# A change to a kernel

A Trainium2 kernel in Tile. Each change is traced through the code before it is run; then its result is given, and at the end why.

## The reference

~~~python
import math
import jax, jax.numpy as jnp
from jax import lax
import numpy as np
D_MODEL = 1024
BATCH = 1
SEQ = 1024
DEPTH = 2
N_A_LAYERS = DEPTH // 2
N_B_LAYERS = DEPTH - N_A_LAYERS
GLA_HEADS = 4
GLA_DK = D_MODEL // 2
GLA_DV = D_MODEL
GLA_HK = GLA_DK // GLA_HEADS
GLA_HV = GLA_DV // GLA_HEADS
GLA_GATE_RANK = 16
GLA_GATE_NORM = 16.0
GLA_CHUNK = 64
DIFF_HEADS = 8
DIFF_HD = D_MODEL // (2 * DIFF_HEADS)
DIFF_VD = 2 * DIFF_HD
DIFF_QK = DIFF_HEADS * 2 * DIFF_HD
DIFF_V = DIFF_HEADS * DIFF_VD
Q_BLOCK = 128
ROPE_THETA = 10000.0
D_FF = 2816
CONV_WIDTH = 3
EPS = 1e-6
kernel_name = 'yoco_gla_diffattn_convffn'
def rmsnorm(x, w):
    xf = x.astype(jnp.float32)
    y = xf * lax.rsqrt(jnp.mean(xf * xf, axis=-1, keepdims=True) + EPS)
    return (y * w.astype(jnp.float32)).astype(x.dtype)
def rope_tables(seq):
    pos = jnp.arange(seq, dtype=jnp.float32)
    inv = ROPE_THETA ** (-jnp.arange(0, DIFF_HD, 2, dtype=jnp.float32) / DIFF_HD)
    f = pos[:, None] * inv[None, :]
    emb = jnp.concatenate([f, f], axis=-1)
    return jnp.cos(emb), jnp.sin(emb)
def apply_rope(x, cos, sin):
    c = cos[None, :, None, None, :]
    s = sin[None, :, None, None, :]
    x1, x2 = jnp.split(x, 2, axis=-1)
    rot = jnp.concatenate([-x2, x1], axis=-1)
    return (x.astype(jnp.float32) * c + rot.astype(jnp.float32) * s).astype(x.dtype)
def gla_mix(h, w_qkvg, w_gk1, w_gk2, b_gk, onorm_w, w_o):
    B, S, _ = h.shape
    C = GLA_CHUNK
    N = S // C
    proj = h @ w_qkvg
    q, k, v, g = jnp.split(proj, [GLA_DK, 2 * GLA_DK, 2 * GLA_DK + GLA_DV], axis=-1)
    gk = jax.nn.log_sigmoid(((h @ w_gk1) @ w_gk2 + b_gk).astype(jnp.float32)) / GLA_GATE_NORM
    def heads_k(t):
        return t.astype(jnp.float32).reshape(B, N, C, GLA_HEADS, GLA_HK).transpose(0, 3, 1, 2, 4)
    q = heads_k(q) * (GLA_HK ** -0.5)
    k = heads_k(k)
    gk = heads_k(gk)
    v = v.astype(jnp.float32).reshape(B, N, C, GLA_HEADS, GLA_HV).transpose(0, 3, 1, 2, 4)
    b = jnp.cumsum(gk, axis=3)
    b_last = b[:, :, :, -1:, :]
    q_in = q * jnp.exp(b)
    k_in = k * jnp.exp(-b)
    k_end = k * jnp.exp(b_last - b)
    causal = jnp.tril(jnp.ones((C, C), dtype=bool))
    scores = jnp.einsum('bhncd,bhnjd->bhncj', q_in, k_in)
    scores = jnp.where(causal, scores, 0.0)
    o_intra = jnp.einsum('bhncj,bhnje->bhnce', scores, v)
    contrib = jnp.einsum('bhncd,bhnce->bhnde', k_end, v)
    decay = jnp.exp(b_last[:, :, :, 0, :])
    def step(state, inp):
        d, c = inp
        return d[..., None] * state + c, state
    init = jnp.zeros((B, GLA_HEADS, GLA_HK, GLA_HV), jnp.float32)
    _, s_prev = lax.scan(step, init, (jnp.moveaxis(decay, 2, 0), jnp.moveaxis(contrib, 2, 0)))
    s_prev = jnp.moveaxis(s_prev, 0, 2)
    o_inter = jnp.einsum('bhncd,bhnde->bhnce', q_in, s_prev)
    o = (o_intra + o_inter).transpose(0, 2, 3, 1, 4).reshape(B, S, GLA_HEADS, GLA_HV)
    o = rmsnorm(o.astype(h.dtype), onorm_w).reshape(B, S, GLA_DV)
    o = o * jax.nn.silu(g)
    return o @ w_o
def shared_kv(h, kv_norm_w, w_kv, cos, sin):
    B, S, _ = h.shape
    kv = rmsnorm(h, kv_norm_w) @ w_kv
    k, v = jnp.split(kv, [DIFF_QK], axis=-1)
    k = apply_rope(k.reshape(B, S, DIFF_HEADS, 2, DIFF_HD), cos, sin)
    v = v.reshape(B, S, DIFF_HEADS, DIFF_VD)
    return k, v
def diff_attn(h, k_sh, v_sh, w_q, lam_p, subln_w, w_o, lam_init, cos, sin):
    B, S, _ = h.shape
    q = apply_rope((h @ w_q).reshape(B, S, DIFF_HEADS, 2, DIFF_HD), cos, sin)
    lp = lam_p.astype(jnp.float32)
    lam = jnp.exp(jnp.sum(lp[0] * lp[1])) - jnp.exp(jnp.sum(lp[2] * lp[3])) + lam_init
    nqb = S // Q_BLOCK
    qb = jnp.moveaxis(q.reshape(B, nqb, Q_BLOCK, DIFF_HEADS, 2, DIFF_HD), 1, 0)
    kpos = jnp.arange(S)
    scale = DIFF_HD ** -0.5
    def block(args):
        qblk, i = args
        s = jnp.einsum('bqhcd,bkhcd->bhcqk', qblk, k_sh).astype(jnp.float32) * scale
        qpos = i * Q_BLOCK + jnp.arange(Q_BLOCK)
        mask = kpos[None, :] <= qpos[:, None]
        s = jnp.where(mask[None, None, None], s, -jnp.inf)
        p = jax.nn.softmax(s, axis=-1)
        a = p[:, :, 0] - lam * p[:, :, 1]
        return jnp.einsum('bhqk,bkhe->bqhe', a.astype(v_sh.dtype), v_sh)
    o = lax.map(block, (qb, jnp.arange(nqb)))
    o = jnp.moveaxis(o, 0, 1).reshape(B, S, DIFF_HEADS, DIFF_VD)
    o = rmsnorm(o, subln_w) * (1.0 - lam_init)
    return o.reshape(B, S, DIFF_V) @ w_o
def conv_ffn(h, w_in, conv_w, conv_b, w_out):
    S = h.shape[1]
    u = h @ w_in
    up = jnp.pad(u, ((0, 0), (CONV_WIDTH - 1, 0), (0, 0)))
    c = sum(up[:, j:j + S, :] * conv_w[j] for j in range(CONV_WIDTH)) + conv_b
    a, g = jnp.split(c, 2, axis=-1)
    return (jax.nn.silu(g) * a) @ w_out
def setup_inputs(seed: int = 0) -> dict:
    key = jax.random.key(seed)
    ks = jax.random.split(key, 24)
    def nrm(k, shape, scale):
        return jax.random.normal(k, shape, jnp.float32) * scale
    def gain(k, shape):
        return 1.0 + 0.02 * jax.random.normal(k, shape, jnp.float32)
    D = D_MODEL
    return {
        'x': nrm(ks[0], (BATCH, SEQ, D), 1.0),
        'attn_norm_w': gain(ks[1], (DEPTH, D)),
        'ffn_norm_w': gain(ks[2], (DEPTH, D)),
        'gla_w_qkvg': nrm(ks[3], (N_A_LAYERS, D, 2 * GLA_DK + 2 * GLA_DV), D ** -0.5),
        'gla_w_gk1': nrm(ks[4], (N_A_LAYERS, D, GLA_GATE_RANK), D ** -0.5),
        'gla_w_gk2': nrm(ks[5], (N_A_LAYERS, GLA_GATE_RANK, GLA_DK), GLA_GATE_RANK ** -0.5),
        'gla_b_gk': nrm(ks[6], (N_A_LAYERS, GLA_DK), 0.1),
        'gla_onorm_w': gain(ks[7], (N_A_LAYERS, GLA_HV)),
        'gla_w_o': nrm(ks[8], (N_A_LAYERS, GLA_DV, D), GLA_DV ** -0.5),
        'kv_norm_w': gain(ks[9], (D,)),
        'w_kv': nrm(ks[10], (D, DIFF_QK + DIFF_V), D ** -0.5),
        'diff_w_q': nrm(ks[11], (N_B_LAYERS, D, DIFF_QK), D ** -0.5),
        'diff_lambda': nrm(ks[12], (N_B_LAYERS, 4, DIFF_HD), 0.1),
        'diff_subln_w': gain(ks[13], (N_B_LAYERS, DIFF_VD)),
        'diff_w_o': nrm(ks[14], (N_B_LAYERS, DIFF_V, D), DIFF_V ** -0.5),
        'ffn_w_in': nrm(ks[15], (DEPTH, D, 2 * D_FF), D ** -0.5),
        'ffn_conv_w': nrm(ks[16], (DEPTH, CONV_WIDTH, 2 * D_FF), CONV_WIDTH ** -0.5),
        'ffn_conv_b': nrm(ks[17], (DEPTH, 2 * D_FF), 0.02),
        'ffn_w_out': nrm(ks[18], (DEPTH, D_FF, D), D_FF ** -0.5),
        'final_norm_w': gain(ks[19], (D,)),
    }
def reference(x, attn_norm_w, ffn_norm_w, gla_w_qkvg, gla_w_gk1, gla_w_gk2, gla_b_gk, gla_onorm_w, gla_w_o,
              kv_norm_w, w_kv, diff_w_q, diff_lambda, diff_subln_w, diff_w_o,
              ffn_w_in, ffn_conv_w, ffn_conv_b, ffn_w_out, final_norm_w):
    S = x.shape[1]
    cos, sin = rope_tables(S)
    h = x
    k_sh = None
    v_sh = None
    for l in range(DEPTH):
        if l == N_A_LAYERS:
            k_sh, v_sh = shared_kv(h, kv_norm_w, w_kv, cos, sin)
        a_in = rmsnorm(h, attn_norm_w[l])
        if l < N_A_LAYERS:
            h = h + gla_mix(a_in, gla_w_qkvg[l], gla_w_gk1[l], gla_w_gk2[l], gla_b_gk[l], gla_onorm_w[l], gla_w_o[l])
        else:
            j = l - N_A_LAYERS
            lam_init = 0.8 - 0.6 * math.exp(-0.3 * l)
            h = h + diff_attn(a_in, k_sh, v_sh, diff_w_q[j], diff_lambda[j], diff_subln_w[j], diff_w_o[j], lam_init, cos, sin)
        h = h + conv_ffn(rmsnorm(h, ffn_norm_w[l]), ffn_w_in[l], ffn_conv_w[l], ffn_conv_b[l], ffn_w_out[l])
    return rmsnorm(h, final_norm_w)
_drawn_inputs = setup_inputs
def setup_inputs(seed=0):
    import zlib
    import numpy as np
    out = dict(_drawn_inputs(seed))
    spreads = {}
    factors = {'ffn_norm_w': 2.716,
     'gla_onorm_w': 3.798,
     'kv_norm_w': 3.954,
     'diff_subln_w': 5.78,
     'final_norm_w': 2.83}
    for name, (base, spread) in spreads.items():
        noise = np.random.default_rng([zlib.crc32(name.encode()), seed]).standard_normal(out[name].shape)
        drawn = base * np.exp(spread * noise) if base else spread * noise
        out[name] = __import__('jax').numpy.asarray(drawn.astype(out[name].dtype))
    for name, factor in factors.items():
        out[name] = (out[name] * factor).astype(out[name].dtype)
    return out
~~~

## The kernel

This version passes the check below. Parts that the changes do not touch are left out, as marked.

~~~python
import math
from collections import deque
from contextlib import ExitStack
import concourse.bass as bass
import concourse.tile as tile
from concourse import mybir
from concourse._compat import with_exitstack
F32 = mybir.dt.float32
F32R = mybir.dt.float32r
BF16 = mybir.dt.bfloat16
AF = mybir.ActivationFunctionType
ALU = mybir.AluOpType
AX = mybir.AxisListType
P = 128
S = 1024
D = 1024
ND = D // P
NB = S // P
HALF = 512
# ... lines 20 to 25 stand in the diff
DORD = (0, 4, 1, 5, 2, 6, 3, 7)
T256 = 7
WIN = 4
LASTF = 4
EX = 2
SK = 1
PF = (4, 4)
CV = (2, 3, 4, 5)
# ... lines 34 to 39 left out
def trunk(
    ctx: ExitStack,
    tc: tile.TileContext,
    xT: bass.AP,
    gains: bass.AP,
    gk1: bass.AP,
    gk2: bass.AP,
    bgk: bass.AP,
    onorm: bass.AP,
    w_gla: bass.AP,
    w_go: bass.AP,
    w_in: bass.AP,
    conv: bass.AP,
    w_out: bass.AP,
    w_v: bass.AP,
    w_k: bass.AP,
    w_q: bass.AP,
    lam_p: bass.AP,
    subln: bass.AP,
    w_do: bass.AP,
    cos_t: bass.AP,
    sin_t: bass.AP,
    ident_t: bass.AP,
    maskb_t: bass.AP,
    out: bass.AP,
):
    nc = tc.nc
    PE, ACT, DVE, POOL = nc.tensor, nc.scalar, nc.vector, nc.gpsimd
# ... lines 68 to 74 stand in the diff
        count[0] += 1
        return f"{s}_{count[0]}"
    def U(name, dt=F32):
        return up.tile([P, 1026], dt, tag="u", name=uid(name))[:, 0:1024]
    def rawtile(name):
# ... lines 80 to 85 stand in the diff
        eng.tensor_tensor(out=o, in0=a, in1=b, op=op)
    def stt(eng, o, a, s, b, op0, op1):
        eng.scalar_tensor_tensor(out=o, in0=a, scalar=s, in1=b, op0=op0, op1=op1)
    def lo_of(eng, lo, x, hi, scale=1.0):
        stt(eng, lo, x, scale, hi.bitcast(F32), ALU.mult, ALU.subtract)
    ctx.enter_context(tc.manual_schedule(engines={PE.engine, ACT.engine, nc.sync.engine}))
    ACT.preload_act_table_set("natural_log_exp_and_others")
    gains_sb = const.tile([P, 6, ND], F32, name="gains_sb")
# ... lines 94 to 103 left out
    for hd in range(GH):
# ... lines 105 to 118 left out
    for hh in range(AH):
        plan.append((w_k[hh], (G_KV, 0, 8)))
        plan.append((w_q[hh], (G_ATTN1, 0, 8)))
# ... lines 122 to 124 left out
    loaded, ready = deque(), deque()
    nxt, pair, held = [0], [], [False]
    LOADS, AHEAD, WENG = 3, 2, DVE
    def emit_load():
# ... lines 129 to 131 left out
        for src in srcs:
            raws.append(rawtile("raw"))
            nc.sync.dma_start(raws[-1], src)
        loaded.append((raws, g))
    def emit_split(eng=None):
        eng = eng or WENG
# ... lines 138 to 142 left out
        raws, g = loaded.popleft()
# ... lines 144 to 147 left out
        raw, = raws
        hi = U("wh", F32R)
        lo = U("wl", F32R)
        if g is not None:
            gi, k0, nk = g
            rv = raw.rearrange("p (k n) -> p k n", k=nk)
            gb = gains_sb[:, gi, k0:k0 + nk].unsqueeze(2).broadcast_to([P, nk, 1024 // nk])
            tt(eng, rv, rv, gb, ALU.mult)
        ACT.activation(hi, raw, AF.Copy)
        if eng is POOL:
            tt(POOL, lo, raw, hi.bitcast(F32), ALU.subtract)
        else:
            lo_of(DVE, lo, raw, hi)
        ready.append((hi, lo))
    def halves(x, name, eng=None):
        t = U(name, F32R)
        ACT.activation(t[:, H(0)], x, AF.Copy)
        if eng is POOL:
            tt(POOL, t[:, H(1)], x, t[:, H(0)].bitcast(F32), ALU.subtract)
        else:
            lo_of(DVE, t[:, H(1)], x, t[:, H(0)])
        return t
    def sums(ra, rg):
        tmp = U("wt")
        a11, a12, a21, a22 = ra[:, H(0)], ra[:, H(1)], rg[:, H(0)], rg[:, H(1)]
        s1, s2 = tmp[:, H(0)], tmp[:, H(1)]
# ... lines 174 to 177 left out
    def pieces(ra, rg):
        a11, a12, s3, a22, s1, s2 = sums(ra, rg)
# ... lines 180 to 194 left out
        for a11, a12, s3, a22, s1, s2 in xs:
# ... lines 196 to 204 left out
    def prefetch(n, eng=None):
# ... lines 206 to 215 left out
    def proj_half(w, X, hf, ps=None, ks=range(ND)):
# ... lines 217 to 228 left out
    def rsqrt_begin(ssq_ps, n, width, eps=None):
        m = sm.tile([P, NB], F32, tag="rs_m", name=uid("rs_m"))[:, 0:width]
        y0 = sm.tile([P, NB], F32, tag="rs_y", name=uid("rs_y"))[:, 0:width]
        if eps is None:
            DVE.tensor_scalar(out=m, in0=ssq_ps, scalar1=1.0 / n, scalar2=EPS, op0=ALU.mult, op1=ALU.add)
        else:
            stt(DVE, m, ssq_ps, 1.0 / n, eps, ALU.mult, ALU.add)
        tt(POOL, y0, m, nhalf[:, 0:width], ALU.pow)
        return m, y0
    def rsqrt_end(y, width, m, y0):
        t = sm.tile([P, NB], F32, tag="rs_t", name=uid("rs_t"))[:, 0:width]
        tt(DVE, t, m, y0, ALU.mult)
        tt(DVE, t, t, y0, ALU.mult)
        DVE.tensor_scalar(out=t, in0=t, scalar1=-0.5, scalar2=1.5, op0=ALU.mult, op1=ALU.add)
        tt(DVE, y, y0, t, ALU.mult)
    def bcast_rows(col8, sl):
        ps = PS("rb")
        for i, b in enumerate(range(sl.start // P, sl.stop // P)):
            PE.matmul(ps[:, i * P:(i + 1) * P], col8[:, b:b + 1].broadcast_to([P, P]), ident, start=True, stop=True)
        return ps
    def split(x, scale=1.0, eng=DVE):
        xh = U("xh", F32R)
        xl = U("xl", F32R)
        ACT.activation(xh, x, AF.Copy, scale=scale)
        if eng is POOL:
            tt(POOL, xl, x, xh.bitcast(F32), ALU.subtract)
        else:
            lo_of(DVE, xl, x, xh, scale)
        return xh, xl
    class Norm:
        pool_adds = ND - 1
        def __init__(self, g=None, want_split=True):
            self.X, self.n, self.g, self.want = [], 0, g, want_split
        def add(self, x):
            d = self.n
            self.n += 1
            if self.want:
                self.X.append(split(x, scale=1.0 if self.g is None else gain(self.g, d)))
            if d == 0:
                self.acc = U("ssq")
                tt(POOL, self.acc, x, x, ALU.mult)
# ... lines 270 to 273 left out
        def finish1(self):
            st = PS("st")
            for b in range(NB):
                PE.matmul(st[:, b:b + 1], self.acc[:, b * P:(b + 1) * P], ones[:, 0:1], start=True, stop=True)
            self.rtok = sm.tile([P, NB], F32, tag="rtok", name=uid("rtok"), bufs=2)
            rsqrt_small(self.rtok, st[:, 0:NB], D, NB)
# ... lines 280 to 283 left out
    class Wide:
        def __init__(self, g, hs):
            self.g, self.hs, self.x = g, hs, {}
            self.acc = U("ssq")
            self.rtok = sm.tile([P, NB], F32, tag="rtok", name=uid("rtok"), bufs=2)
            self.f = {q: [] for q in ("11", "21", "22", "t1", "t2", "t3", "t4")}
        def add(self, d, hf, x):
# ... lines 291 to 295 left out
            else:
                sq = U("sq")[:, 0:HALF]
                ACT.activation(sq, b, AF.Square)
                tt(DVE, a, a, sq, ALU.add)
        def begin(self, hf):
            st = PS("st")
            for b in range(4 * hf, 4 * hf + 4):
                PE.matmul(st[:, b:b + 1], self.acc[:, b * P:(b + 1) * P], ones[:, 0:1], start=True, stop=True)
            self.rs = rsqrt_begin(st[:, 4 * hf:4 * hf + 4], D, 4)
        def end(self, hf):
            rsqrt_end(self.rtok[:, 4 * hf:4 * hf + 4], 4, *self.rs)
            self.ps = bcast_rows(self.rtok, H(hf))
        def scaled(self, d, hf):
            x = self.x[d][:, H(hf)]
            stt(DVE, x, x, gain(self.g, d), self.ps, ALU.mult, ALU.mult)
            return x
        def factor0(self, d):
            self.f["11" if d < ND // 2 else "21"].append(halves(self.scaled(d, 0), "xp"))
        def factors1(self):
            f, n = self.f, ND // 2
            a1, a2 = ([self.x[q * n + d][:, H(0)] for d in range(n)] for q in range(2))
            b2 = [self.scaled(n + d, 1) for d in range(n)]
            for d in range(n):
                f["22"].append(halves(b2[d], "xp"))
# ... lines 320 to 332 stand in the diff
            self.x.clear()
    class Late:
        def __init__(self, g, hs):
            self.g, self.hs, self.X, self.begun, self.ps = g, hs, [None] * ND, set(), {}
            self.acc = U("ssq")
            self.rtok = sm.tile([P, NB], F32, tag="rtok", name=uid("rtok"), bufs=2)
            self.rbc = U("rbc")
        def add(self, d, sl, x):
# ... lines 341 to 350 left out
            if self.X[d] is None:
                self.X[d] = (U("xh", F32R), U("xl", F32R)) if self.g is None else U("hg")
            t = self.X[d]
            if self.g is None:
                ACT.activation(t[0][:, sl], x, AF.Copy)
                lo_of(DVE, t[1][:, sl], x, t[0][:, sl])
            else:
                ACT.activation(t[:, sl], x, AF.Copy, scale=gain(self.g, d))
# ... lines 359 to 361 left out
        def begin(self, sl):
            st = PS("st")
            b0, b1 = sl.start // P, sl.stop // P
            for b in range(b0, b1):
                PE.matmul(st[:, b:b + 1], self.acc[:, b * P:(b + 1) * P], ones[:, 0:1], start=True, stop=True)
            self.rs = rsqrt_begin(st[:, b0:b1], D, b1 - b0)
        def end(self, sl):
            b0, b1 = sl.start // P, sl.stop // P
            rsqrt_end(self.rtok[:, b0:b1], b1 - b0, *self.rs)
        def spread(self, sl):
# ... lines 372 to 375 left out
            ACT.activation(self.rbc[:, sl], ps, AF.Copy)
            for q in range(0, sl.stop - sl.start, 256):
                self.ps[sl.start + q] = ps[:, q:q + 256]
        def finish2(self, sl):
            self.spread(sl)
            if self.g is not None:
                for q in range(sl.start, sl.stop, 256):
                    self.write(slice(q, q + 256), range(ND), (2, 5))
        def write(self, sl, ds, pool):
            for d in ds:
# ... lines 386 to 388 left out
                if d in pool:
                    tt(POOL, o, self.X[d][:, sl], self.rbc[:, sl], ALU.mult)
                else:
                    tt(DVE, o, self.X[d][:, sl], self.ps[sl.start], ALU.mult)
                if d % 2 == 1:
                    nc.sync.dma_start(out.rearrange("d p t -> p d t")[:, d - 1:d + 1, sl], self.o)
    hs = [[dram.tile([P, S], F32, name=f"hs{l}_{d}") for d in range(ND)] for l in range(2)]
    td = [[dram.tile([P, 7, 2, HALF], F32, name=f"td{l}_{j}") for j in range((NF // 2 + 1) // 2)] for l in range(2)]
    nm = Norm(G_ATTN0)
    X = nm.X
    tps, qps = [PS("pf"), PS("pf")], [PS("pf"), PS("pf")]
    AHEAD, LOADS = 0, 0
    for d in range(ND):
# ... lines 402 to 406 left out
        for hf in range(2):
            if d == 0:
                proj_half(ws, X, hf, tps[hf], [d])
                continue
            for j, x in enumerate(X[d]):
                PE.matmul(tps[hf], wg[:, d], x[:, H(hf)], start=False, stop=(d == ND - 1 and j == 1))
# ... lines 413 to 439 left out
    class Decay:
        def __init__(self, hd):
            self.hd = hd
        def gate(self):
            bias = bgk_sb[:, self.hd:self.hd + 1]
# ... lines 445 to 528 left out
            sg = sm.tile([P, GV], F32, tag="t256", name=uid("sg"), bufs=T256)
# ... lines 530 to 563 left out
                s = sm.tile([P, GV], F32, tag="t256", name=uid("state"), bufs=T256)
# ... lines 565 to 571 left out
            junk = sm.tile([P, GV], F32, tag="t256", name=uid("junk"), bufs=T256)
# ... lines 573 to 599 left out
    def gate_rank():
# ... lines 601 to 603 left out
        ACT.activation(T, tf, AF.Copy)
# ... lines 605 to 612 left out
    for hd in range(GH):
# ... lines 614 to 632 left out
    def og_load(k):
        t = rawtile("ogr")
        nc.sync.dma_start(t, od[k // 2][:, k % 2])
        O.append(split(t))
    for k in range(OGP):
        after(GH - 1, 12 - OGP + k, og_load, k)
    def run_side(u):
        for f, a in side.pop(u, ()):
            f(*a)
    for hd in range(GH):
        begin(hd)
        for u in range(12):
            if u < 2:
                hds[hd].q(u)
            elif u < 4:
# ... lines 648 to 651 left out
    del X
    nf = Wide(G_FFN0, hs[0])
    wos = [take() for _ in range(4)]
    pss = [PS("wo") for _ in range(4)]
# ... lines 656 to 662 left out
    for e in range(2):
        oh, ol = U("oh", F32R), U("ol", F32R)
        for j in range(2):
            src = prev.og[j][:, H(e)]
            ACT.activation(oh[:, H(j)], src, AF.Copy)
            lo_of(DVE, ol[:, H(j)], src, oh[:, H(j)])
        O.append((oh, ol))
    hx = []
    for hf in range(2):
        for d in range(ND):
# ... lines 673 to 675 left out
                if d >= 4:
                    wos.append(take())
            elif d == ND - 1:
                prefetch(PF[0])
            t = hx[d]
            ps = proj_half(wos[d], O, hf, *((pss[d], range(ND - 2, ND)) if hf == 0 and d < 4 else ()))
            tt(DVE, t[:, H(hf)], ps, t[:, H(hf)], ALU.add)
# ... lines 683 to 695 stand in the diff
    def ffn(l, nm, g):
        nonlocal AHEAD
        nonlocal LOADS
        F = nm.f
        FS = ("11", "t2", "21", "t3", "t1", "t4", "22")
        up_tiles = {}
        def mid(i, n, o):
            ua, ug = up_tiles[i]
            a1, a2, g1, g2 = (t[:, 2 + q * HALF:2 + (q + 1) * HALF] for t in (ua, ug) for q in range(2))
            if i < 2:
                if n == 0:
                    ACT.activation(g1, o, AF.Copy)
                elif n == 2:
                    tt(DVE, a1, o, g1, ALU.add)
                elif n == 6:
                    ACT.activation(a2, o, AF.Copy)
                elif n == 4:
                    ACT.activation(g2, o, AF.Copy)
                    tt(DVE, a2, o, a2, ALU.add)
                elif n == 1:
                    tt(DVE, g1, o, g1, ALU.add)
                    tt(POOL, a2, a2, g1, ALU.add)
                elif n == 3:
# ... lines 719 to 723 left out
            if n == 0:
                ACT.activation(a1, o, AF.Copy)
            elif n == 1:
                tt(DVE, a2, o, a1, ALU.add)
            elif n == 2:
                tt(DVE, a1, o, a1, ALU.add)
            elif n == 3:
                tt(DVE, g1, o, a2, ALU.add)
            elif n == 4:
                tt(DVE, g2, o, g1, ALU.add)
                tt(DVE, a2, o, a2, ALU.add)
            elif n == 5:
# ... lines 736 to 738 left out
        def product(i, n):
            if n == 0:
                ut = [up.tile([P, 1026], F32, tag="u", name=uid("u")) for _ in range(2)]
# ... lines 742 to 745 left out
            o = PS("pf")
            fs = F[FS[n]]
            for k in range(ND // 2):
                wh, wl = w[:, k * P:(k + 1) * P], w[:, HALF + k * P:HALF + (k + 1) * P]
                xh, xl = fs[k][:, H(0)], fs[k][:, H(1)]
                PE.matmul(o, wh, xh, start=(k == 0), stop=False)
                PE.matmul(o, wl, xh, start=False, stop=False)
                PE.matmul(o, wh, xl, start=False, stop=(k == ND // 2 - 1))
            return o
        def conv_0(f, ut):
            c = U("c")
            ACT.activation(c, ut[:, 2:2 + S], AF.Identity, scale=cv[:, l, f, 2:3], bias=cv[:, l, f, 3:4])
            return c
        def conv_1(f, ut, c):
            stt(DVE, c, ut[:, 1:1 + S], cv[:, l, f, 1:2], c, ALU.mult, ALU.add)
            stt(DVE, c, ut[:, 0:S], cv[:, l, f, 0:1], c, ALU.mult, ALU.add)
# ... lines 762 to 766 left out
        def conv_g0(i):
            cg[i] = conv_0(NF + i, up_tiles[i][1])
            conv_1(NF + i, up_tiles.pop(i)[1], cg[i])
        def conv_g1(i):
            gt = cg.pop(i)
            ACT.activation(gt, gt, AF.Silu)
            a = ca.pop(i)
            tt(DVE, a, a, gt, ALU.mult)
# ... lines 775 to 907 left out
        for g_, (n, j) in enumerate(steps):
# ... lines 909 to 948 left out
            if l == 1 and n == 6 and j == NJ - LASTF - 1:
                for d in range(4):
                    x = ht[d][:, H(0)]
                    tt(DVE, x, acc.pop((n, d)), x, ALU.add)
# ... lines 953 to 960 left out
        parts = [H(0)] if l == 0 else [slice(0, 256), slice(256, 512)]
# ... lines 962 to 977 left out
    nkv = ffn(0, nf, None)
    AHEAD = 2
    lp = U("lp")[:, 0:4 * HD].rearrange("p (a d) -> p a d", a=4)
    nc.sync.dma_start(lp, lam_p.rearrange("p (a d) -> p a d", a=4))
    sub_sb = const.tile([P, 1], F32, name="sub_sb")
    nc.sync.dma_start(sub_sb, subln)
    maskb = const.tile([P, P], BF16, name="maskb")
    identb = const.tile([P, P], BF16, name="identb")
    DVE.tensor_copy(identb, ident)
    mraw = U("mraw")[:, 0:P]
# ... lines 988 to 993 stand in the diff
        tt(DVE, lj[:, j], lp[:, 2 * j], lp[:, 2 * j + 1], ALU.mult)
    DVE.tensor_reduce(out=ls, in_=lj, axis=AX.X, op=ALU.add)
    le = sm.tile([P, 2], F32, tag="le", name="le", bufs=1)
    ACT.activation(le, ls, AF.Exp)
    nlam = const.tile([P, 1], F32, name="nlam")
    tt(DVE, nlam, le[:, 1:2], le[:, 0:1], ALU.subtract)
    DVE.tensor_scalar(out=nlam, in0=nlam, scalar1=-LAM_INIT, scalar2=None, op0=ALU.add)
    sub_w = const.tile([P, 1], F32, name="sub_w")
    DVE.tensor_scalar(out=sub_w, in0=sub_sb, scalar1=1.0 - LAM_INIT, scalar2=None, op0=ALU.mult)
    vd = [dram.tile([NB, P, 512], F32, name=f"vd{c}") for c in range(2)]
    kd = [dram.tile([P, S], F32, name=f"kd{i}") for i in range(AH)]
    qd = [dram.tile([P, S], F32, name=f"qd{i}") for i in range(AH)]
    def v_block(c, n, ws):
        vp = PS("vp")
        tk = slice(n * P, (n + 1) * P)
        for k in range(ND):
            xh, xl = X[k]
            wh = ws[k // 2][0][:, H(k % 2)]
            wl = ws[k // 2][1][:, H(k % 2)]
            PE.matmul(vp, xh[:, tk], wh, start=(k == 0), stop=False)
            PE.matmul(vp, xh[:, tk], wl, start=False, stop=False)
            PE.matmul(vp, xl[:, tk], wh, start=False, stop=(k == ND - 1))
        return vp
    def v_out(c, n, vp):
        vt = U("vt")[:, 0:512]
        ACT.activation(vt, vp, AF.Copy, scale=nkv.rtok[:, n:n + 1])
        nc.sync.dma_start(vd[c][n], vt)
    vws = {}
    def v_unit(c, k, n):
        if k == 0:
            vws[c] = [take() for _ in range(4)]
# ... lines 1025 to 1029 left out
    for c in range(2):
        for k, n in enumerate((4, 5, 6, 7, 0, 1, 2, 3)):
# ... lines 1032 to 1038 left out
            v_out(*pend.pop(0))
# ... lines 1040 to 1043 left out
    nc.sync.dma_start(sinr, sin_t)
    tt(POOL, cosr, cosr, nkv.rbc, ALU.mult)
    tt(POOL, sinr, sinr, nkv.rbc, ALU.mult)
    rp, tails, stores = {}, deque(), deque()
    def rope_end(eng=None):
        eng = eng or SIDE
        while stores:
            nc.sync.dma_start(*stores.popleft())
        while tails:
            dst, y, xw = tails.popleft()
            tt(eng, xw, xw, sinr, ALU.mult)
            tt(eng, y, y, xw, ALU.add)
            stores.append((dst, y))
    def rope_unit(dst, sc, hf, part):
        rope_end()
        if hf == 0 and part == 0:
            rp["w"] = take()
            rp["xsb"] = U("xsb")
            rp["y"] = U("y")
        xsb, y = rp["xsb"], rp["y"]
        ps = rp["ps"] = proj_half(rp["w"], X, hf, rp["ps"] if part else None, range(4 * part, 4 * part + 4))
        if part == 0:
            return
        ACT.activation(xsb[:, H(hf)], ps, AF.Copy, scale=sc)
        stt(DVE, y[:, H(hf)], ps, sc, cosr[:, H(hf)], ALU.mult, ALU.mult)
        if hf == 0:
# ... lines 1070 to 1169 stand in the diff
            self.al[p] = [U("al", F32R) for _ in range(nt)]
            c0 = ((2 * p + 1) % 4) * 256
            for t in (self.ah[p][-1], self.al[p][-1]):
# ... lines 1173 to 1179 stand in the diff
                for b in range(nbk):
                    kb = 4 * t + b
                    PE.transpose(tp[:, b * P:(b + 1) * P], a[:, kb * P:(kb + 1) * P], ident)
                src = tp[:, 0:nbk * P].rearrange("p (b q) -> p b q", q=P)
                dh = self.ah[p][t].rearrange("p (b q) -> p b q", q=256)[:, 0:nbk, j * P:(j + 1) * P]
                dl = self.al[p][t].rearrange("p (b q) -> p b q", q=256)[:, 0:nbk, j * P:(j + 1) * P]
                ACT.activation(dh, src, AF.Copy)
                lo_of(DVE, dl, src, dh)
        def values(self, p):
            pv = PS("pv")
            nk = 2 * p + 2
            ah, al = self.ah.pop(p), self.al.pop(p)
            for kb in range(nk):
                t, c0 = kb // 4, (kb % 4) * 256
                vs = slice(kb * VD, (kb + 1) * VD)
                PE.matmul(pv[:, 0:256], self.vh[:, vs], ah[t][:, c0:c0 + 256], start=(kb == 0), stop=False)
                PE.matmul(pv[:, 0:256], self.vl[:, vs], ah[t][:, c0:c0 + 256], start=False, stop=False)
                PE.matmul(pv[:, 0:256], self.vh[:, vs], al[t][:, c0:c0 + 256], start=False, stop=(kb == nk - 1))
            sq = sm.tile([P, 256], F32, tag="t256", name=uid("osq"), bufs=T256)
            ACT.activation(sq, pv[:, 0:256], AF.Square)
            ACT.activation(self.osb[:, p * 256:(p + 1) * 256], pv[:, 0:256], AF.Copy)
            self.sq[p] = sq
        def squares(self, p):
            st = PS("sv")
            sq = self.sq.pop(p)
            for j in range(2):
                PE.matmul(st[:, j:j + 1], sq[:, j * P:(j + 1) * P], ones[:, 0:1], start=True, stop=True)
# ... lines 1207 to 1213 stand in the diff
            for hf in range(2):
                stt(DVE, self.osb[:, H(hf)], self.osb[:, H(hf)], sub_w, bcast_rows(self.ro, H(hf)), ALU.mult, ALU.mult)
    osp = [dram.tile([P, S], F32, name=f"osp{i}") for i in range(AH - 2)]
    h, on, wdo = {}, [], {}
    n1 = Wide(G_FFN1, hs[1])
    def residual(d):
        X[d] = None
        t = U("h")
        nc.sync.dma_start(t, hs[1][d])
        h[d] = t
    osr = deque()
    def o_load(q):
        t = U("osr")
        nc.sync.dma_start(t, osp[q])
        osr.append(t)
    def o_split():
        on.append(split(osr.popleft(), eng=OE))
    def wo_unit(g, d, hf, ks=range(4)):
# ... lines 1232 to 1237 stand in the diff
            ops[u] = PS("dwo")
        o = ops[u]
        sl = H(hf)
        for k in ks:
            wd = slice(k * 2 * P + e * P, k * 2 * P + e * P + P)
            a, b = on[4 * g + k]
            PE.matmul(o, wh[:, wd], a[:, sl], start=(k == 0), stop=False)
            PE.matmul(o, wl[:, wd], a[:, sl], start=False, stop=False)
            PE.matmul(o, wh[:, wd], b[:, sl], start=False, stop=(k == 3))
        if 3 not in ks:
            return
        ops[u] = None
        tt(DVE, h[d][:, sl], o, h[d][:, sl], ALU.add)
        if g == 1:
            n1.add(d, hf, h[d])
        if hf == 1:
            if e == 1:
                del wdo[g, j]
            if d == ND - 1:
# ... lines 1257 to 1268 stand in the diff
        for e, *x in todo.get(j, ()):
            e(*x)
    WENG, SIDE = DVE, POOL
    fill = {s: [] for s in range(-2, steps)}
    def spread(units, s0, s1):
        n = s1 - s0 + 1
        for s in range(n):
            fill[s0 + s] += units[len(units) * s // n:len(units) * (s + 1) // n]
    spread([u for a in range(2, AH) for u in kq_units(a)], -2, KQE)
    fill[KQE + 1].append((rope_end, RE))
    fill[KQE + 2].append((rope_end,))
    spread([(o_load, q) for q in range(4)], OL, OL + 1)
    spread([(o_split,) for q in range(4)], OS, OS + 1)
    spread([(residual, d) for d in DORD], RS, RS + 1)
    spread([(o_load, q) for q in (4, 5)], steps - 4, steps - 3)
    spread([(wo_unit, 0, d, hf) for d in DORD for hf in range(2)], WOB, steps - 1)
    for s in range(-2, steps + 5):
        a, i = divmod(s + 2, NB)
        if a < AH:
            hd = heads[a]
# ... lines 1289 to 1292 left out
        if 0 <= s - 1 < steps and j % 2 == 1:
            heads[b].values(j // 2)
        b, j = divmod(s, NB)
        if 0 <= s < steps:
            heads[b].turn(j)
        if 0 <= s + 1 < steps:
            b, j = divmod(s + 1, NB)
            heads[b].combine(j)
            if j % 2 == 0:
                heads[b].clear(j // 2)
        if a < AH:
# ... lines 1304 to 1325 stand in the diff
            b, j = divmod(s - 2, NB)
            if j % 2 == 1:
                heads[b].squares(j // 2)
            if j == NB - 1:
                heads[b].norm1()
        if 0 <= s - 3 < steps:
            b, j = divmod(s - 3, NB)
            if j == NB - 1:
                heads[b].norm2()
        if 0 <= s - 4 < steps:
            b, j = divmod(s - 4, NB)
            if j == NB - 1:
                hd = heads.pop(b)
                hd.finish()
                if b < AH - 2:
                    nc.sync.dma_start(osp[b], hd.osb)
                elif b == AH - 2:
                    last = [split(hd.osb, eng=POOL)]
                else:
                    last.append(split(hd.osb))
        if s == steps - 1:
            AHEAD, LOADS, WENG = 2, 3, DVE
            o_split()
            o_split()
            on.append(last[0])
        if steps <= s < steps + 3:
            for d in DORD[2 * (s - steps):2 * (s - steps) + 2]:
                wo_unit(1, d, 0, range(3))
    on.append(last[1])
    for hf in range(2):
        for u, d in enumerate(DORD):
            if hf == 1 and u == ND - 1:
# ... lines 1358 to 1371 stand in the diff
    f = {k: np.asarray(v) for k, v in inputs.items()}
    a = {}
    c = np.ascontiguousarray
    a["xT"] = c(f["x"][0].T.reshape(ND, P, S))
    def pd(v):
        return v.reshape(-1, P).T
    a["gains"] = c(np.concatenate([pd(f["attn_norm_w"][0]), pd(f["ffn_norm_w"][0]), pd(f["ffn_norm_w"][1]),
                                   pd(f["kv_norm_w"]), pd(f["attn_norm_w"][1]), pd(f["final_norm_w"])], axis=1))
    def kt(w, k0=0, nk=ND):
        return w.reshape(ND, P, -1)[k0:k0 + nk].transpose(1, 0, 2).reshape(P, -1)
    g1 = f["gla_w_gk1"][0]
    pad = np.zeros((D, P), np.float32)
# ... lines 1384 to 1387 left out
    pad = np.zeros((P, GH * GK), np.float32)
# ... lines 1389 to 1391 left out
    a["bgk"] = c(f["gla_b_gk"][0].reshape(GH, P).T)
    a["onorm"] = c(np.broadcast_to(f["gla_onorm_w"][0][None], (P, GV)))
    w = f["gla_w_qkvg"][0]
    ch = []
    for hd in range(GH):
        ch.append(kt(w[:, hd * GK:(hd + 1) * GK]))
        ch.append(kt(w[:, 512 + hd * GK:512 + (hd + 1) * GK]))
        vg = np.concatenate([w[:, 1024 + hd * GV:1024 + (hd + 1) * GV], w[:, 2048 + hd * GV:2048 + (hd + 1) * GV]], axis=1)
        for j in range(4):
            ch.append(kt(vg, 2 * j, 2))
    a["w_gla"] = c(np.stack(ch))
    def cols(w):
        return c(np.stack([kt(w[:, i * P:(i + 1) * P]) for i in range(w.shape[1] // P)]))
    a["w_go"] = cols(f["gla_w_o"][0])
    a["w_in"] = c(np.stack([cols(f["ffn_w_in"][l]) for l in range(2)]))
    cw = np.concatenate([f["ffn_conv_w"], f["ffn_conv_b"][:, None]], axis=1)
    a["conv"] = c(cw.reshape(2, 4, 2 * NF, P).transpose(3, 0, 2, 1).reshape(P, -1))
# ... lines 1409 to 1418 stand in the diff
    freq = (10000.0 ** (-np.arange(0, HD, 2, dtype=np.float64) / HD)).astype(np.float32)
    ang = (np.arange(S, dtype=np.float32)[None, :] * freq[:, None]).astype(np.float64)
# ... lines 1421 to 1427 stand in the diff
_INS = ["xT", "gains", "gk1", "gk2", "bgk", "onorm", "w_gla", "w_go", "w_in", "conv", "w_out", "w_v", "w_k", "w_q",
        "lam_p", "subln", "w_do", "cos_t", "sin_t", "ident_t", "maskb_t"]
def kernel(**inputs):
    import numpy as np
    import concourse.bacc as _bacc
    from concourse.bass_utils import run_bass_kernel_spmd as _run
    a = _layout(inputs)
# ... lines 1435 to 1444 left out
    o = np.asarray(r.results[0]["out_0"])
    return np.ascontiguousarray(o.reshape(D, S).T)[None]
~~~

## The check

Each version is built for the chip and then run in the instruction-level simulator with its race detector on. The run must end, and the outputs must be finite and agree with the reference within bounds. A version can fail by a data race, a semaphore race, a deadlock, NaN or inf, wrong values, a read of memory that it has not written, or a refusal by the build. The simulator fills memory that was never written with NaN and refuses most reads of bytes that still belong to an earlier tile. Tile gives a tile its slot at its first write; tiles of one tag take their slots in the order in which the code first writes them, while other ready work may be reordered; a deadlock over slots is found when the kernel is built.

## Change 1, to the kernel above

~~~diff
--- before.py
+++ after.py
@@ -20,6 +20,7 @@
 EPS = 1e-6
 GH, GK, GV, GR = 4, 128, 256, 16
 AH, HD, VD = 8, 64, 128
+HR = HD // 2
 DFF = 2816
 NF = DFF // P
 NSLOT = 44
@@ -68,7 +69,8 @@
     const = ctx.enter_context(tc.tile_pool(name="const", bufs=1))
     up = ctx.enter_context(tc.tile_pool(name="up", bufs=NSLOT))
     sm = ctx.enter_context(tc.tile_pool(name="sm", bufs=3))
-    pp = ctx.enter_context(tc.tile_pool(name="pp", bufs=8, space=bass.MemoryType.PSUM))
+    banks = ctx.enter_context(ExitStack())
+    pp = banks.enter_context(tc.tile_pool(name="pp", bufs=8, space=bass.MemoryType.PSUM))
     dram = ctx.enter_context(tc.tile_pool(name="dram", bufs=1, space=bass.MemoryType.DRAM))
     count = [0]
     def uid(s):
@@ -80,6 +82,12 @@
         return up.tile([P, 1024], F32, tag="raw", name=uid(name), bufs=4)
     def PS(name):
         return pp.tile([P, 512], F32, tag="p", name=uid(name))
+    def PS2(name):
+        return pp.tile([P, 1024], F32, tag="p2", name=uid(name), bufs=2)
+    def pool_of_banks(name, n):
+        nonlocal pp
+        banks.close()
+        pp = banks.enter_context(tc.tile_pool(name=name, bufs=n, space=bass.MemoryType.PSUM, reuse_waits="tile"))
     def H(hf):
         return slice(hf * HALF, (hf + 1) * HALF)
     def tt(eng, o, a, b, op):
@@ -320,13 +328,13 @@
             b1 = [self.scaled(d, 1) for d in range(n)]
             for d in range(n):
                 tt(DVE, a1[d], b1[d], a1[d], ALU.subtract)
-                tt(POOL, b1[d], b2[d], b1[d], ALU.subtract)
                 f["t1"].append(halves(a1[d], "xp"))
             for d in range(n):
                 tt(DVE, a1[d], b2[d], a1[d], ALU.subtract)
                 f["t2"].append(halves(a1[d], "xp"))
             for d in range(n):
-                f["t3"].append(halves(b1[d], "xp", POOL))
+                tt(DVE, b1[d], b2[d], b1[d], ALU.subtract)
+                f["t3"].append(halves(b1[d], "xp"))
             for d in range(n):
                 tt(DVE, a2[d], a2[d], a1[d], ALU.subtract)
                 f["t4"].append(halves(a2[d], "xp"))
@@ -683,13 +691,13 @@
             nf.add(DORD[d], hf, t)
             if hf == 1:
                 wos[d] = None
-                if d == 0:
+                if d == 1:
                     nf.begin(0)
-                elif d == 1:
+                elif d == 2:
                     nf.end(0)
-                elif d < 6:
-                    nf.factor0(d - 2)
-                    nf.factor0(d + 2)
+                elif 3 <= d < 7:
+                    nf.factor0(d - 3)
+                    nf.factor0(d + 1)
     del O, wos, pss, t, hx
     cv = const.tile([P, 2, 2 * NF, 4], F32, name="cv")
     nc.sync.dma_start(cv, conv.rearrange("p (l f c) -> p l f c", l=2, c=4))
@@ -988,6 +996,7 @@
     nc.sync.dma_start(mraw, maskb_t)
     DVE.tensor_copy(maskb, mraw)
     X = nkv.X
+    pool_of_banks("pa", 4)
     ls = sm.tile([P, 2], F32, tag="ls", name="ls", bufs=1)
     lj = U("lj")[:, 0:2 * HD].rearrange("p (a d) -> p a d", a=2)
     for j in range(2):
@@ -1070,100 +1079,75 @@
             return
         rp.clear()
         xw = U("xw")
-        for q in range(2):
-            nc.sync.dma_start(xw[q * HD:(q + 1) * HD], xsb[HD - q * HD:P - q * HD])
+        for r in range(0, P, HR):
+            nc.sync.dma_start(xw[r:r + HR], xsb[r ^ HR:(r ^ HR) + HR])
         tails.append((dst, y, xw))
     def kq_units(hh):
         return [(rope_unit, dst, sc, hf, part) for dst, sc in ((kd[hh], 1.0), (qd[hh], HD ** -0.5))
                 for hf in range(2) for part in range(2)]
     class Attn:
         def __init__(self, hh):
-            self.KS, self.q, self.qb = [], [], {}
+            self.qk, self.raw = {}, {}
             self.p, self.ah, self.al, self.sp, self.sq = {}, {}, {}, {}, {}
-            self.hh, self.raw, self.vraw = hh, deque(), deque()
+            self.hh = hh
         def load(self, j):
+            r = rawtile("st")
+            self.raw[j] = r
             if j < 2:
-                r = U("q2")
-                self.q.append(r)
-            else:
-                r = rawtile("st")
-                (self.raw if j < 4 else self.vraw).append(r)
-            if j < 4:
-                src = (qd, kd)[j // 2][self.hh].rearrange("(a c r) s -> c a r s", a=2, c=2)[j % 2]
-                nc.sync.dma_start(r[0:HD], src)
-                nc.sync.dma_start(r[HD:P], src)
+                nc.sync.dma_start(r, (qd, kd)[j][self.hh])
             else:
                 e = (self.hh % 4) * VD
                 nc.sync.dma_start(r.rearrange("p (b e) -> p b e", e=VD),
                                   vd[self.hh // 4].rearrange("b p e -> p b e")[:, :, e:e + VD])
-        def k_stack(self):
-            r = self.raw.popleft()
-            hi = U("sh", F32R)
-            ACT.activation(hi, r, AF.Copy)
-            tt(SIDE, hi[HD:P], r[HD:P], hi[HD:P].bitcast(F32), ALU.subtract)
-            self.KS.append(hi)
+        def qk_split(self, j):
+            self.qk[j] = split(self.raw.pop(j), eng=SIDE)
         def v_split(self):
-            self.vh, self.vl = split(self.vraw.popleft(), eng=SIDE)
-        def q_split(self, i):
-            qs = slice(i * P, (i + 1) * P)
-            qh = sm.tile([P, 2 * P], F32R, tag="t256", name=uid("qh"), bufs=T256)
-            ql = sm.tile([P, 2 * P], F32R, tag="t256", name=uid("ql"), bufs=T256)
-            for c in range(2):
-                o = slice(c * P, (c + 1) * P)
-                ACT.activation(qh[:, o], self.q[c][:, qs], AF.Copy)
-                tt(POOL, ql[:, o], self.q[c][:, qs], qh[:, o].bitcast(F32), ALU.subtract)
-            self.qb[i] = qh, ql
+            self.vh, self.vl = split(self.raw.pop(2), eng=SIDE)
         def begin(self):
             self.osb = U("osb")
             self.ss = sm.tile([P, NB], F32, tag="ss", name=uid("ss"), bufs=2)
-            self.s2 = sm.tile([P, NB], F32, tag="s2", name=uid("s2"), bufs=2)
+            self.s1, self.s2 = (sm.tile([P, NB], F32, tag="s2", name=uid("s2"), bufs=4) for _ in range(2))
         def scores(self, i):
             L = (i + 1) * P
-            qh, ql = self.qb.pop(i)
+            qs = slice(i * P, (i + 1) * P)
+            (qh, ql), (kh, kl) = self.qk[0], self.qk[1]
             nch = 2 if L > HALF else 1
-            self.sp[i] = sps = [], []
+            ts = [PS2("sp") for _ in range(nch)]
+            self.sp[i] = ts if nch == 2 else [ts[0][:, H(0)], ts[0][:, H(1)]], ts
+            sps = [[x[:, H(t)] for t in range(nch)] for x in ts] if nch == 2 else [[ts[0][:, H(c)]] for c in range(2)]
+            for t in range(nch):
+                l = min(L - t * HALF, HALF)
+                n = max(l, 256)
+                diag = t == nch - 1
+                ks = slice(t * HALF, t * HALF + n)
+                for j, (q, k) in enumerate(((qh, kh), (ql, kh), (qh, kl))):
+                    for c in range(2):
+                        r = slice(c * HD, (c + 1) * HD)
+                        PE.matmul(sps[c][t][:, 0:n], q[r, qs], k[r, ks], start=(j == 0), stop=(j == 2 and not diag))
             for c in range(2):
-                for t in range(nch):
-                    sp = PS("sp")
-                    sps[c].append(sp)
-                    l = min(L - t * HALF, HALF)
-                    n = max(l, 256)
-                    ks = self.KS[c][:, t * HALF:t * HALF + n]
-                    diag = t == nch - 1
-                    PE.matmul(sp[:, 0:n], qh[:, c * P:(c + 1) * P], ks, start=True, stop=False)
-                    PE.matmul(sp[:, 0:n], ql[:, c * P:(c + 1) * P], ks, start=False, stop=not diag)
-                    if diag:
-                        PE.matmul(sp[:, l - P:l], identb, maskb, start=False, stop=True)
+                PE.matmul(sps[c][-1][:, l - P:l], identb, maskb, start=False, stop=True)
         def weights(self, i):
             L = (i + 1) * P
-            sps = self.sp.pop(i)
-            mx = sm.tile([P, 2, 2], F32, tag="mx", name=uid("mx"))
-            sums = sm.tile([P, 2, 2], F32, tag="sums", name=uid("sums"))
+            sps, ts = self.sp.pop(i)
+            mx = sm.tile([P, 2], F32, tag="mx", name=uid("mx"))
             if L <= HALF:
                 e = U("e")
                 es = [e[:, H(0)], e[:, H(1)]]
+                DVE.reduce_max(mx, ts[0].rearrange("p (c k) -> p c k", c=2)[:, :, 0:L], axis=AX.X, negate=True)
             else:
                 es = [U("e"), U("e")]
-            for c in range(2):
-                for t, sp in enumerate(sps[c]):
-                    DVE.reduce_max(mx[:, c, t:t + 1], sp[:, 0:min(L - t * HALF, HALF)], axis=AX.X, negate=True)
+            for c, s in enumerate((self.s1, self.s2)):
                 if L > HALF:
-                    tt(DVE, mx[:, c, 0:1], mx[:, c, 0:1], mx[:, c, 1:2], ALU.min)
-                for t, sp in enumerate(sps[c]):
-                    l = min(L - t * HALF, HALF)
-                    ACT.activation(es[c][:, t * HALF:t * HALF + l], sp[:, 0:l], AF.Exp, bias=mx[:, c, 0:1],
-                                   accum_out=sums[:, c, t:t + 1])
-            self.p[i] = es, sums
+                    DVE.reduce_max(mx[:, c:c + 1], sps[c][:, 0:L], axis=AX.X, negate=True)
+                ACT.activation(es[c][:, 0:L], sps[c][:, 0:L], AF.Exp, bias=mx[:, c:c + 1], accum_out=s[:, i:i + 1])
+            self.p[i] = es
         def combine(self, i):
             L = (i + 1) * P
-            es, sums = self.p[i]
-            if L > HALF:
-                tt(DVE, sums[:, :, 0], sums[:, :, 0], sums[:, :, 1], ALU.add)
+            es = self.p[i]
             rc = sm.tile([P, 2], F32, tag="rc", name=uid("rc"))
-            DVE.reciprocal(rc[:, 0:1], sums[:, 1, 0:1])
-            stt(DVE, rc[:, 1:2], sums[:, 0, 0:1], nlam, rc[:, 0:1], ALU.mult, ALU.mult)
+            DVE.reciprocal(rc[:, 0:1], self.s2[:, i:i + 1])
+            stt(DVE, rc[:, 1:2], self.s1[:, i:i + 1], nlam, rc[:, 0:1], ALU.mult, ALU.mult)
             stt(DVE, es[0][:, 0:L], es[1][:, 0:L], rc[:, 1:2], es[0][:, 0:L], ALU.mult, ALU.add)
-            stt(DVE, self.s2[:, i:i + 1], sums[:, 0, 0:1], EPS, sums[:, 0, 0:1], ALU.mult, ALU.mult)
         def clear(self, p):
             nt = (2 * p + 2 + 3) // 4
             self.ah[p] = [U("ah", F32R) for _ in range(nt)]
@@ -1173,7 +1157,7 @@
                 POOL.memset(t[:, c0:c0 + P].bitcast(F32), 0.0)
         def turn(self, i):
             p, j = divmod(i, 2)
-            a = self.p.pop(i)[0][0]
+            a = self.p.pop(i)[0]
             for t in range((i + 4) // 4):
                 nbk = min(4, i + 1 - 4 * t)
                 tp = PS("tp")
@@ -1207,7 +1191,8 @@
             DVE.tensor_copy(self.ss[:, 2 * p:2 * p + 2], st[:, 0:2])
         def norm1(self):
             self.ro = sm.tile([P, NB], F32, tag="ro", name=uid("ro"), bufs=2)
-            self.rs = rsqrt_begin(self.ss, VD, NB, self.s2)
+            stt(DVE, self.s1, self.s1, EPS, self.s1, ALU.mult, ALU.mult)
+            self.rs = rsqrt_begin(self.ss, VD, NB, self.s1)
         def norm2(self):
             rsqrt_end(self.ro, NB, *self.rs)
         def finish(self):
@@ -1232,6 +1217,9 @@
         e, j = divmod(d, 4)
         if (g, j) not in wdo:
             wdo[g, j] = take() + ([None] * 4,)
+            if g == 1 and j < 2:
+                t = PS2("dwo")
+                wdo[g, j][2][0], wdo[g, j][2][2] = t[:, H(0)], t[:, H(1)]
         wh, wl, ops = wdo[g, j]
         u = e * 2 + hf
         if ops[u] is None:
@@ -1257,12 +1245,11 @@
                 on[4 * g:4 * g + 4] = [None] * 4
     steps = AH * NB
     OE = POOL
-    KQE, OL, OS, RS, WOB, RE = 48, 47, 49, 49, 51, DVE
+    KQE, OL, OS, RS, WOB, RE = 44, 44, 45, 45, 47, DVE
     AHEAD, LOADS = 1, 2
     heads = {0: Attn(0)}
-    todo = {0: [(heads[0].load, 4)], 6: [(heads[0].load, 2), (heads[0].load, 3)], 8: [(heads[0].k_stack,)],
-            9: [(heads[0].k_stack,), (heads[0].v_split,)], 10: [(heads[0].load, 0), (heads[0].load, 1)],
-            14: [(heads[0].q_split, 0)], 15: [(heads[0].q_split, 1)]}
+    todo = {0: [(heads[0].load, 2)], 6: [(heads[0].load, 1)], 9: [(heads[0].qk_split, 1), (heads[0].v_split,)],
+            10: [(heads[0].load, 0)], 13: [(heads[0].qk_split, 0)]}
     SIDE = DVE
     for j, (f, *args) in enumerate(kq_units(0) + kq_units(1)):
         f(*args)
@@ -1304,22 +1291,16 @@
             hd.weights(i)
             if i == 1 and a > 0:
                 hd.v_split()
-            if i < NB - 2:
-                hd.q_split(i + 2)
             if a + 1 < AH:
-                if i == 3:
+                if i == 2:
                     heads[a + 1] = Attn(a + 1)
+                    heads[a + 1].load(1)
+                if i == 4:
+                    heads[a + 1].load(0)
+                    heads[a + 1].qk_split(1)
+                if i == 6:
+                    heads[a + 1].qk_split(0)
                     heads[a + 1].load(2)
-                    heads[a + 1].load(3)
-                if i == 5:
-                    heads[a + 1].load(0)
-                    heads[a + 1].load(1)
-                if i in (5, 6):
-                    heads[a + 1].k_stack()
-                if i >= 6:
-                    heads[a + 1].q_split(i - 6)
-                if i == 7:
-                    heads[a + 1].load(4)
         for f, *args in fill.pop(s, ()):
             f(*args)
         if 0 <= s - 2 < steps:
@@ -1358,14 +1339,15 @@
                 prefetch(PF[1])
             wo_unit(1, d, hf, range(3 if hf == 0 and u < 6 else 0, 4))
             if hf == 1:
-                if u == 0:
+                if u == 1:
                     n1.begin(0)
-                elif u == 1:
+                elif u == 2:
                     n1.end(0)
-                elif u < 6:
-                    n1.factor0(u - 2)
-                    n1.factor0(u + 2)
+                elif 3 <= u < 7:
+                    n1.factor0(u - 3)
+                    n1.factor0(u + 1)
     h.clear()
+    pool_of_banks("pf", 8)
     ffn(1, n1, G_FINAL)
 def _layout(inputs):
     import numpy as np
@@ -1409,10 +1391,8 @@
     a["w_out"] = c(f["ffn_w_out"].reshape(2, NF, P, D))
     wkv = f["w_kv"]
     a["w_v"] = c(np.stack([kt(wkv[:, 1024 + g * 512:1024 + (g + 1) * 512], 2 * j, 2) for g in range(2) for j in range(4)]))
-    def rope_cols(w):
-        return cols(w.reshape(D, AH, 2, 2, HD // 2).transpose(0, 1, 3, 2, 4).reshape(D, D))
-    a["w_k"] = rope_cols(wkv[:, :1024])
-    a["w_q"] = rope_cols(f["diff_w_q"][0])
+    a["w_k"] = cols(wkv[:, :1024])
+    a["w_q"] = cols(f["diff_w_q"][0])
     a["lam_p"] = c(np.broadcast_to(f["diff_lambda"][0].reshape(1, -1), (P, 4 * HD)))
     a["subln"] = c(f["diff_subln_w"][0][:, None])
     a["w_do"] = c(f["diff_w_o"][0].reshape(2, 4, P, 2, 4, P).transpose(0, 4, 2, 1, 3, 5).reshape(ND, P, D))
@@ -1421,7 +1401,7 @@
     co = np.cos(ang).astype(np.float32)
     si = np.sin(ang).astype(np.float32)
     a["cos_t"] = c(np.concatenate([co, co, co, co]))
-    a["sin_t"] = c(np.concatenate([-si, -si, si, si]))
+    a["sin_t"] = c(np.concatenate([-si, si, -si, si]))
     a["ident_t"] = np.eye(P, dtype=np.float32)
     a["maskb_t"] = np.where(np.arange(P)[None, :] > np.arange(P)[:, None], np.float32(NEG), np.float32(0)).astype(np.float32)
     return a
~~~

### Trace

1. The diff in order.
 - `HR = HD // 2` is 32.
 - `pp` moves under `banks`. `PS2` gives [P,1024] tiles under tag "p2" with 2 slots. `pool_of_banks` reopens the PSUM pool.
 - `factors1`: the b2-b1 subtract moves from POOL to DVE, into the t3 loop.
 - The `nf` calls move one trip later. "pa" opens with 4 slots.
 - `rope_unit`: four 32-partition DMAs into `xw`.
 - `Attn`: q and k as full hi/lo pairs, scores by 64-row halves, row sums in `s1` and `s2`.
 - `turn` and `norm1` follow the new storage.
 - `wo_unit` g=1, j<2 preloads PS2 halves.
 - Schedule constants, `todo` and the loop body's loads change.
 - The `n1` calls move one trip later. "pf" opens with 8 slots.
 - Host layout: natural column order, new sin signs.

2. PSUM space. Tag "p" in "pa" takes 4 × 2 KiB = 4 banks. "p2" takes 2 × 4 KiB = 4 banks. The sum is 8, the whole PSUM. No "p2" tile exists while the first pool or "pf" is open, so those hold 8 one-bank slots. This fits exactly.

3. Does any PSUM tile outlive its pool? At "pa", `nkv.ps` is empty: `spread` fills it only where `self.g` is set, and that is None for nkv. `pend` starts after the switch. At "pf", `n1.ps` comes from `n1.end(0)` at u=2 and is read by `factor0` at u=3..6, before the switch. Every `ops[u]` is consumed by its `tt` into `h`. `PS` and `PS2` look up `pp` at call time, so later tiles use the new pool. The ordering of old readers against new writers is Tile's; `reuse_waits="tile"` only narrows it to the users of each tile's own bank.

4. Scores, i=0. L=128, nch=1, l=128, n=256. `ts[0]` holds c=0 in its first bank and c=1 in its second. For each j, c=0 uses partitions 0:64 and c=1 uses 64:128, so the two row tiles work concurrently. Do they meet in one bank? `sps[0][0]` is H(0) and `sps[1][0]` is H(1), which are different banks. For i=7, nch=2, each c has its own two-bank tile: four distinct banks. The Trainium skill (PSUM) warns of different row tiles in one bank at once; here each bank gets one row tile, then the mask matmul over all 128 rows, which shares those row groups and follows in TensorE's order. The start partitions 0 and 64 are legal. Closed for row tiles.

5. Accumulation flags. j=0 has start=True on columns 0:n and clears only its own bank. j=1 and j=2 cover the same n columns, and the mask adds at `l-P:l` of the last chunk. For i=4, t=1 has l=128, n=256, with the mask at 0:128 of the second bank. Nothing reopens a bank in the middle.

6. Scores values. Products qh·kh, ql·kh and qh·kl omit only ql·kl, which is negligible. The tuple `ts if nch == 2 else [...], ts` parses as (list, ts), which `weights` unpacks. For L≤512 one reduction over `[:, :, 0:L]` gives mx [P,2]. For larger L each c is reduced over its two-bank tile. Columns 0:L are all written. ScalarE and VectorE may read PSUM across banks. Exp takes the negated maximum as bias, and accum_out fills column i of `s1` or `s2`.

7. Normalisation. `combine` forms rc = nlam·s1/s2, as before. `norm1` squares `s1` in place with EPS after `combine(7)`, and all eight columns have been written by then. Tag "s2" has 4 slots and a head takes 2, so two neighbouring heads coexist. Head b's `norm1` comes two steps after its last turn, far before head b+2 writes. `self.p[i] = es` agrees with `pop(i)[0]` in `turn`.

8. Rope. Natural columns give rows c·64 + half·32 + r. `xw[r] = xsb[r ^ 32]`: for r=0 this is 32:64, for r=96 it is 64:96. The signs -si, si, -si, si give -x2 for the first half and x1 for the second, in both c. The weight columns h·128 + c·64 + d match the reference reshape. The cos rows repeat four times. Q and K carry the same order, and the four DMAs cover all 128 partitions. Correct.

9. Are `kd` and `qd` stored before they are read? Head 0: k ends at unit 3, rotates at unit 4, stores at 5, loads at 6. q ends at 7, stores at 9, loads at 10. Head 1: `load(1)` at s=0 and `load(0)` at s=2; its q stores at s=-1. The 48 remaining units over s=-2..44 end with q of head 7 at 44, rotate at 45, store at 46; head 7 loads k at s=48 and q at s=50. Head 2's k is done near s=1 and loads at s=8. All follow their writers.

10. Tag "raw" has 4 slots. In the loop the peak is at i=4: `load(0)` precedes `qk_split(1)`, so two "st" tiles are outstanding beside one loaded weight, since LOADS=2 counts loaded and ready together. That makes 3. `load(2)` follows `qk_split(0)` at i=6. No excess is visible.

11. Bank waits. "p2": at i≥4 scores take both slots, and the next scores wait for that step's Exp. The Exp needs that score, its maximum from VectorE and earlier work, so no ring is seen here. "p": a rope tile is held over a step, and pv, tp and sv are short. In the tail, PS2 holds j=0 and j=1 (four banks) after the last scores; j=2 holds two "p" banks from s=steps+2. `finish` at s=steps+3 needs broadcast tiles from the other two. The length of `pend` lies in omitted lines; the printed lines show no excess.

12. Moved constants. `X[d] = None` starts at s=45, after the last projection at 44. `osp[3]` is stored at s=35 and loaded by 45; `osp[5]` at s=51 and loaded by 61. `o_split` has two loaded tiles at 45. `wo_unit` begins at 48, after the splits and `h`. Could the "u" slots run out with residuals now near the peak of a head? The new q and k take four tiles where q2 and sh took four; the residuals come earlier, and the omitted allocations prevent a total. This stays open.

13. `factors1`: b1 is read unmodified by a1 in the first loop, then overwritten as b2-b1 in the third. Same value. The `factor0` indices run 0..3 and 4..7 over d=3..6, later than before. Closed.

14. Weighing. The riskiest new access is the concurrent 64-row score matmuls, closed by the separate banks in `sps`. The residual doubts are "u" slot pressure around s=45 and the pool switch. No printed line yields a failure, so the forecast is a pass.

Verdict before the run: it passes the check (chance of passing: 77 in 100).

### Result

The version passed the check. It also gave the right result on a Trainium2 chip.

## Why change 1 passed

A near version produced NaN or inf:

~~~text
NonfiniteError: qd5_8651 has 131072 nan elements, 100%
~~~

From that version to this one:

~~~diff
--- before.py
+++ after.py
@@ -1246,5 +1246,5 @@
     steps = AH * NB
     OE = POOL
-    KQE, OL, OS, RS, WOB, RE = 48, 47, 49, 49, 51, DVE
+    KQE, OL, OS, RS, WOB, RE = 44, 44, 45, 45, 47, DVE
     AHEAD, LOADS = 1, 2
     heads = {0: Attn(0)}
~~~

The fragile place is the DRAM round trip through `qd`. `load(0)` for the next head now runs at `i == 4`, and the body executes it before `fill.pop(s, ())`. A q projection needs two further units after its last one: one `rope_end` rotates, the next sends the store. The store must be written in the code before the load, since a load traced first has no earlier writer to depend on.

With KQE 44, 48 units spread over 47 steps. Head 5's last q unit falls at s=29, the rotation at 30 and the store at 31; its load is at s=34. Heads 2 to 6 have a margin of three steps, head 7 four (46 against 50).

With KQE 48 there are 51 steps. Head 5's q ends at s=31, rotates at 33 and stores in the fill of s=34, after that step's load. Head 4 still fits (store 25, load 26), so head 5 is the first to fail, as `qd5_8651` with 131072 NaN, all of 128 × 1024, shows. The kernel before the change also used 48, but loaded q at `i == 5`, s=35 for head 5. The rule comes from the code's order; NaN for unwritten memory is the simulator's rule.

The trace in hindsight. The forecast was right. Step 9 decided it: it set stores against loads and its figures for heads 0, 1 and 7 recount correctly. It never computed q of heads 2 to 6, where the margin is three steps, as for head 1; "All follow their writers" is nevertheless true.

Step 12 undercounts in "`o_split` has two loaded tiles at 45": two `o_load` run at s=44 and two more precede the splits in s=45, so four are loaded.

Step 14 named the 64-row score matmuls as riskiest; the near run shows the q store order as a demonstrated risk. Steps 10, 11 and 12 rested partly on left-out lines. The pass settles the doubts about "u" slots, `pend` and the pool switch for this version.

To carry over. When a change moves a load of a DRAM scratch tile earlier in a software-pipelined loop, compute for every head the step that emits its store, including delayed flushes, and the order of load and fill inside one step.
